# A change to a kernel

A Trainium2 kernel in raw Bass. Each change is traced through the code before it is run; then its result is given, and at the end why.

## The inputs

From the reference program:

~~~python
D_MODEL = 1024
BATCH = 1
SEQ = 1024
DEPTH = 1
DEC_BATCH = 1
DEC_SEQ = 32
PAST_LEN = 128
CHUNK = 64
Q_BLOCK = 128
RET_HEADS = 4
RET_DK = 128
RET_DV = 256
DA_HEADS = 4
DA_DK = 128
DA_DV = 256
D_FF = 2816
CONV_W = 3
PLE_DIM = 256
ROPE_THETA = 10000.0
EPS = 1e-6
RET_QK = RET_HEADS * RET_DK
RET_V = RET_HEADS * RET_DV
DA_QK = DA_HEADS * 2 * DA_DK
DA_V = DA_HEADS * DA_DV
IN_WIDTHS = (RET_QK, RET_QK, RET_V, RET_V, DA_QK, DA_QK, DA_V, D_MODEL, D_MODEL)
D_IN = sum(IN_WIDTHS)
SPLIT_IDX = [int(v) for v in np.cumsum(IN_WIDTHS)[:-1]]
kernel_name = 'hybrid_retention_diffattn_stream_step'
_drawn_inputs = setup_inputs
def setup_inputs(seed: int = 0) -> dict:
    key = jax.random.key(seed)
    ks = iter(jax.random.split(key, 32))
    def nrm(shape, scale):
        return jax.random.normal(next(ks), shape, jnp.float32) * scale
    def gain(shape):
        return 1.0 + nrm(shape, 0.02)
    return {
        'x_prompt': nrm((BATCH, SEQ, D_MODEL), 1.0),
        'x_sample': nrm((DEC_BATCH, DEC_SEQ, D_MODEL), 1.0),
        'cache_k': nrm((DEPTH, DEC_BATCH, PAST_LEN, DA_HEADS, 2, DA_DK), 1.0),
        'cache_v': nrm((DEPTH, DEC_BATCH, PAST_LEN, DA_HEADS, DA_DV), 1.0),
        'state_ret': nrm((DEPTH, DEC_BATCH, RET_HEADS, RET_DK, RET_DV), 0.3),
        'state_conv': nrm((DEPTH, DEC_BATCH, CONV_W - 1, 2 * D_FF), 1.0),
        'p_prompt': nrm((DEPTH, BATCH, SEQ, PLE_DIM), 1.0),
        'p_sample': nrm((DEPTH, DEC_BATCH, DEC_SEQ, PLE_DIM), 1.0),
        'g_mix': gain((DEPTH, D_MODEL)),
        'w_in': nrm((DEPTH, D_MODEL, D_IN), D_MODEL ** -0.5),
        'g_qn': gain((DEPTH, DA_DK)),
        'g_kn': gain((DEPTH, DA_DK)),
        'lam_q1': nrm((DEPTH, DA_DK), 0.1),
        'lam_k1': nrm((DEPTH, DA_DK), 0.1),
        'lam_q2': nrm((DEPTH, DA_DK), 0.1),
        'lam_k2': nrm((DEPTH, DA_DK), 0.1),
        'g_dnorm': gain((DEPTH, DA_DV)),
        'w_ret_br': nrm((DEPTH, RET_V, D_MODEL), RET_V ** -0.5),
        'w_da_br': nrm((DEPTH, DA_V, D_MODEL), DA_V ** -0.5),
        'w_out': nrm((DEPTH, D_MODEL, D_MODEL), D_MODEL ** -0.5),
        'g_ffn': gain((DEPTH, D_MODEL)),
        'w_up': nrm((DEPTH, D_MODEL, 2 * D_FF), D_MODEL ** -0.5),
        'conv_w': nrm((DEPTH, CONV_W, 2 * D_FF), CONV_W ** -0.5),
        'conv_b': nrm((DEPTH, 2 * D_FF), 0.02),
        'w_down': nrm((DEPTH, D_FF, D_MODEL), D_FF ** -0.5),
        'g_ple': gain((DEPTH, D_MODEL)),
        'w_ple_gate': nrm((DEPTH, D_MODEL, D_MODEL), D_MODEL ** -0.5),
        'w_ple': nrm((DEPTH, PLE_DIM, D_MODEL), PLE_DIM ** -0.5),
    }
def setup_inputs(seed=0):
    import zlib
    import numpy as np
    out = dict(_drawn_inputs(seed))
    spreads = {}
    factors = {'g_qn': 6.474, 'g_dnorm': 6.877, 'g_ffn': 2.92, 'conv_b': 4.584, 'g_ple': 8.0}
    for name, (base, spread) in spreads.items():
        noise = np.random.default_rng([zlib.crc32(name.encode()), seed]).standard_normal(out[name].shape)
        drawn = base * np.exp(spread * noise) if base else spread * noise
        out[name] = __import__('jax').numpy.asarray(drawn.astype(out[name].dtype))
    for name, factor in factors.items():
        out[name] = (out[name] * factor).astype(out[name].dtype)
    return out
~~~

## The kernel

This version passes the check below. Parts that the changes do not touch are left out, as marked.

~~~python
import math
from contextlib import ExitStack
import concourse.bass as bass
from concourse import mybir
F32 = mybir.dt.float32
F32R = mybir.dt.float32r
ALU = mybir.AluOpType
ACT = mybir.ActivationFunctionType
AX_X = mybir.AxisListType.X
P = 128
D = 1024
KT = D // P
NP = 1024
NS = 32
NT = NP + NS
PAST = 128
TILES = NP // P + 1
LAST = TILES - 1
THIRD = NT // 3
HEADS = 4
DK, DV = 128, 256
# ... lines 22 to 24 left out
UW = NT + 2 * GAP
# ... lines 26 to 31 left out
C_RQ, C_RK, C_RV, C_RG, C_DQ, C_DK, C_DV, C_GA = 0, 512, 1024, 2048, 3072, 4096, 5120, 6144
GATES = 24
FIRST = 12
# ... lines 35 to 45 left out
EARLY = 2
RET_GATE_SLOT, DIFF_GATE_SLOT = 3, 6
L_B1 = TILES
# ... lines 49 to 58 stand in the diff
    return P if i < LAST else NS
def kernel_program(nc, t):
    with ExitStack() as ctx:
# ... lines 62 to 70 left out
        a_hi = sb("a_hi", [P, KT * NT], F32R)
        a_lo_at = -(-nc.sbuf_base // 32) * 32
        a_lo = sb("a_lo", [P, KT * NT], F32R)
        a_pre = nc.alloc_sbuf_tensor_at("a_pre", [P, KT * NT], F32, offset=a_lo_at)
        full = sb("full", [P, KT * NT])
        scr = sb("scr", [P, 6 * UW])
# ... lines 77 to 84 left out
        ps = ctx.enter_context(nc.psum_tensor("ps", [P, 8, 512], F32))
        gates_d = dram("gates_d", [GATES, P, NT])
        o_d = dram("o_d", [16, P, NT])
        xt_d = dram("xt_d", [KT, P, NT])
        hid_d = dram("hid_d", [FT, P, NT])
        def ahi(k):
            return a_hi[:, k * NT:(k + 1) * NT]
        def alo(k):
            return a_lo[:, k * NT:(k + 1) * NT]
        def apre(k):
            return a_pre[:, k * NT:(k + 1) * NT]
        def x(k):
            return full[:, k * NT:(k + 1) * NT]
        def row(j, n=NT):
            return scr[:, j * UW:j * UW + n]
# ... lines 100 to 106 left out
        xin = scr[:, 0:3 * D].rearrange("p (b n) -> p b n", b=3)
        vecs = scr[:, 3 * D:3 * D + 4 * P].rearrange("p (b n) -> p b n", b=4)
        xn = scr[:, 3 * D + 4 * P:5 * D + 4 * P].rearrange("p (b n) -> p b n", b=2)
        a_pre_k = a_pre[:, :].rearrange("p (k n) -> p k n", k=KT)
        a_lo_k = a_lo[:, :].rearrange("p (k n) -> p k n", k=KT)
        a_hi_k = a_hi[:, :].rearrange("p (k n) -> p k n", k=KT)
        class Carve:
            def __init__(self, tensor, words):
                self.tensor, self.words, self.at = tensor, words, 0
            def take(self, n):
                self.at += n
                assert self.at <= self.words
                return self.tensor[:, self.at - n:self.at]
        f, s = Carve(full, KT * NT), Carve(scr, 6 * UW)
        cos = f.take(8 * 64).rearrange("p (t c) -> p t c", t=8)
        sin = f.take(8 * 64).rearrange("p (t c) -> p t c", t=8)
        gqk = f.take(2 * P).rearrange("p (g c) -> p g c", g=2)
        mask = f.take(2 * P)
# ... lines 125 to 130 stand in the diff
        rope_b = s.take(512)
        qk = s.take(2 * 512).rearrange("p (b n) -> p b n", b=2)
        e0 = s.take(1024)
        e1 = s.take(1024)
        a_w = s.take(1024)
        q_t = s.take(2 * 2 * P).rearrange("p (b m n) -> p b m n", b=2, m=2)
# ... lines 137 to 143 stand in the diff
        q_d = k_t[:, 1, 512:768].rearrange("p (b n) -> p b n", b=2)
        gate_row = scr[:, 512 + 2 * 512 + 1024:512 + 2 * 512 + 1024 + NT]
        s_p, s_s = e0[:, 0:DV], e0[:, DV:2 * DV]
        names = """const_in gain_in vec_in xt_st gain_tr gain_ev vec_tr vec_ev lam_m lam_s lam_e lam_d
            x_tr x_ev_a x_ev_d xs_done xr_done xi_done xn_done xn_tr tail_x gate_part gate_ev gate_sig a_used hid_used sq_done ssq_done ssq_bc rms_rt rms_inv g_scaled
            w_begun tail_begun pre_done hi_done lo_done w_hi_done down_hi w_split acc_done acc_free
            head_const head_in ret_proj rope_m rope_done kd_done v_done qk_tr qk_ev qd_done
            sc_done sm_done o_done kv_done state_done o_sq o_rt o_inv o_nrm ot_tr ot_ev s_out
# ... lines 152 to 157 left out
        S = {n: sem(n) for n in names.split()}
# ... lines 159 to 161 left out
        side_in = [sem(f"side_in{j}") for j in range(3)]
        hid_in = [sem(f"hid_in{j}") for j in range(len(HID_GROUPS) - 1)]
        gate_st = [sem(f"gate_st{j}") for j in range(2)]
        ot_st = [sem(f"ot_st{j}") for j in range(2)]
# ... lines 166 to 181 left out
        def side(q):
            return row(3 + q % 3) if q >= 4 else full[:, k_t_at + q * NT:k_t_at + (q + 1) * NT]
# ... lines 184 to 209 left out
        def _(sp):
# ... lines 211 to 223 left out
            for at, n, name in ((0, 8, "g_mix"), (8, 8, "g_ffn"), (16, 8, "g_ple"), (24, 2, "g_dnorm")):
                sp.dma_start(vecs[at:at + n, 0, :], t[name][0].rearrange("(r c) -> r c", c=P)).then_inc(S["gain_in"], 16)
# ... lines 226 to 244 left out
            for h in range(HEADS):
                at = (C_RQ + h * DK, C_RK + h * DK, C_RV + h * DV, C_RV + h * DV + P, gate_column(FIRST + h))
# ... lines 247 to 266 left out
            for g in range(4):
                sp.wait_ge(S["a_used"], USED_UP + -(-hid_group(g)[1] * THIRD // NT))
# ... lines 269 to 283 left out
        def _(pool):
            def split(before, j, slot, words=8 * P, others=0):
# ... lines 286 to 289 left out
                pool.tensor_scalar(hi, raw, 1.0, 0.0, ALU.mult, ALU.add).then_inc(S["w_hi_done"], 1)
# ... lines 291 to 356 left out
        def _(pe):
# ... lines 358 to 361 left out
            def bank_piece(n, slot, k, c):
                at = slice(k * NT + c * THIRD, k * NT + (c + 1) * THIRD)
# ... lines 364 to 372 left out
            def first_pair(n, slot, ready, by_thirds):
                if by_thirds:
                    for c in range(3):
                        for m in range(2):
                            for k in range(KT):
                                if m == 0:
                                    pe.wait_ge(S["lo_done"], ready + c * KT + k + 1)
# ... lines 380 to 382 left out
                else:
                    for k in range(KT):
                        pe.wait_ge(S["lo_done"], ready + k + 1)
# ... lines 386 to 398 left out
            def first_gate_third(c, tiles):
                pe.wait_ge(S["w_split"], 1)
                pe.wait_ge(S["lo_done"], tiles)
# ... lines 402 to 404 left out
            for step in range(TILES + 1):
# ... lines 406 to 413 left out
                if i >= 0:
                    pe.wait_ge(S["xn_done"], i + 1)
                    if i >= 1:
                        pe.wait_ge(S["pre_done"], i)
# ... lines 418 to 428 left out
            pe.wait_ge(S["pre_done"], TILES)
# ... lines 430 to 443 left out
            def gate_third(bank, slot, c):
                for k in range(KT):
                    at = slice(k * NT + c * THIRD, k * NT + (c + 1) * THIRD)
# ... lines 447 to 461 left out
            with pe.Fori(0, HEADS) as h:
                c9 = h * TILES
                for step in range(TILES + 4):
# ... lines 465 to 499 left out
                    if 0 <= i < TILES:
# ... lines 501 to 504 left out
                        pe.wait_ge(S["qd_done"], c9 + (i + 1))
                        if i >= 1:
# ... lines 507 to 513 stand in the diff
                        if i:
                            last = pe.matmul(out, q_d[:, i % 2, 0:r], s_p if i < LAST else s_s, start=False, stop=True)
                        last.then_inc(S["o_done"], 1)
# ... lines 517 to 519 left out
                    if 0 <= i < TILES:
                        r = rows(i)
                        pe.wait_ge(S["o_nrm"], c9 + (i + 1))
                        if i >= 1:
                            pe.wait_ge(S["ot_ev"], c9 + i)
# ... lines 525 to 528 left out
                        last.then_inc(S["ot_tr"], 1)
                pe.wait_ge(S["ot_ev"], c9 + TILES)
# ... lines 531 to 696 left out
            def down_piece(m, k):
                slot = (U_DOWN + 3 * m + k // 8) % SLOTS
                at = slice(k * THIRD, (k + 1) * THIRD)
                return three(ps[:, (m + 6) % 8, 0:THIRD], (wk(w_hi, slot, k % 8), wk(w_lo, slot, k % 8)),
                             (a_hi[:, at], a_lo[:, at]), k == 0, k == FT - 1)
            with pe.Fori(0, 3) as third:
                pe.wait_ge(S["down_free"], third * 8 + 2)
                for k in range(FT):
                    if k % 8 == 0:
                        pe.wait_ge(S["w_split"], third * 24 + (U_DOWN + 3 + k // 8 + 1))
                    pe.wait_ge(S["lo_done"], third * FT + (L_DOWN + k + 1))
# ... lines 708 to 732 left out
            def ple_transposes(b):
                for i in range(2 * b, min(2 * b + 2, TILES)):
                    r = rows(i)
                    for k in range(2):
                        at = (2 * k + i % 2) * P
# ... lines 738 to 757 left out
            def gate_product(m):
# ... lines 759 to 762 left out
                else:
                    pe.wait_ge(S["rms_rt"], 6)
                    for c in range(3):
                        for k in range(KT):
                            pe.wait_ge(S["lo_done"], L_PLE + c * KT + k + 1)
                            last = bank_piece(1, PG_SLOTS[0], k, c)
                    last.then_inc(S["acc_done"], 1)
            def ple_product(m):
# ... lines 771 to 775 left out
                for k in range(2):
                    at = k * 512 + (m % 4) * P
# ... lines 778 to 791 left out
        def _(act):
            full_k = full[:, :].rearrange("p (k n) -> p k n", k=KT)
            for step in range(TILES + 2):
# ... lines 795 to 813 left out
                if i >= 0:
                    r = rows(i)
                    act.wait_ge(S["pre_done"], i + 1)
                    act.activation(a_hi_k[:, :, i * P:i * P + r], a_pre_k[:, :, i * P:i * P + r],
                                   ACT.Copy).then_inc(S["hi_done"], 1)
            act.wait_ge(S["x_ev_a"], TILES)
            act.wait_ge(S["x_ev_d"], TILES)
            act.dma_start(xt_d.rearrange("k p n -> p k n"), full_k).then_inc(S["xt_st"], 16)
            act.wait_ge(S["lam_s"], 1)
            act.activation(lamt[:, 6:8], ps[:, 6, 0:2], ACT.Exp).then_inc(S["lam_e"], 1)
            def roots_of_means(n, before):
                for c in range(3):
                    act.wait_ge(S["ssq_bc"], before + c + 1)
                    act.activation(third_of(row(0), c), acc(n)[:, c, :], ACT.Sqrt, bias=eps[:, 0:1],
                                   scale=1.0 / D).then_inc(S["rms_rt"], 1)
            def hi_of_scaled(pre0):
                for c in range(3):
                    for k in range(KT):
                        act.wait_ge(S["pre_done"], pre0 + c * KT + k + 1)
                        act.activation(third_of(ahi(k), c), third_of(apre(k), c),
                                       ACT.Copy).then_inc(S["hi_done"], 1)
            def gate(before, j, func, ring=True):
# ... lines 836 to 838 left out
                act.activation(thirds(row(3 + j)), acc(j), func).then_inc(S["acc_free"], 1)
                act.wait_ge(S["acc_free"], before + (j + 1))
                act.dma_start(gates_d[bass.ds(before + j, 1)].rearrange("k p n -> p (k n)"), row(3 + j)).then_inc(gate_st[j], 16)
# ... lines 842 to 846 left out
            with act.Fori(4, FIRST // 2) as g:
                for j in range(2):
                    gate(g * 2, j, ACT.Copy)
# ... lines 850 to 852 left out
            act.wait_ge(S["lo_done"], TILES)
# ... lines 854 to 862 left out
                               scale=1.0 / dim[1]).then_inc(done, 1)
            with act.Fori(0, HEADS) as h:
# ... lines 865 to 870 stand in the diff
                        r = rows(i)
                        act.wait_ge(S["ret_proj"], c9 + (i + 1))
                        act.copy(v_tok[0:r, i, :], ps[0:r, i % 3, 2 * P:4 * P]).then_inc(S["v_done"], 1)
                    i = step - 1
                    if 0 <= i < TILES:
# ... lines 876 to 880 left out
                        act.copy(qk_t[:, i % 2, :].rearrange("p (m n) -> p m n", m=2)[:, :, 0:r],
                                 ps[:, 4, 0:2 * P].rearrange("p (m n) -> p m n", m=2)[:, :, 0:r]).then_inc(S["qk_ev"], 1)
                    i = step - 3
                    if 0 <= i < TILES:
                        r, b = rows(i), i % 2
                        act.wait_ge(S["o_done"], c9 + (i + 1))
                        if i >= 2:
                            act.wait_ge(S["ot_tr"], c9 + (i - 1))
# ... lines 889 to 894 left out
                        act.activation(o_n[0:r, b, :], ps[0:r, 6, 0:DV], ACT.Copy,
                                       scale=st[0:r, 4 + b:5 + b]).then_inc(S["o_nrm"], 1)
# ... lines 897 to 907 stand in the diff
                for i, s_x, name in ((LAST - 1, s_p, "ret_prompt"), (LAST, s_s, "ret_sample")):
                    act.wait_ge(S["state_done"], c9 + (i + 1))
                    act.dma_start(t[name][0, 0][bass.ds(h, 1)].rearrange("h p c -> p (h c)"), s_x).then_inc(S["s_out"], 16)
                act.wait_ge(S["acc_free"], h + (FIRST + 1))
                act.dma_start(gates_d[bass.ds(h + FIRST, 1)].rearrange("k p n -> p (k n)"), gate_row).then_inc(gate_st[0], 16)
                act.wait_ge(gate_st[0], h * 16 + (FIRST // 2 * 16 + 16))
                act.wait_ge(S["s_out"], h * 32 + 32)
                act.wait_ge(ot_st[0], h * (16 * 5) + 16 * 5)
# ... lines 916 to 926 stand in the diff
                act.dma_start(v_tok[:, TILES, :], t["cache_v"][0, 0][:, bass.ds(h, 1)].rearrange("t h d -> t (h d)")).then_inc(S["d_in"], 16)
                for step in range(DIFF_STEPS):
# ... lines 929 to 935 stand in the diff
                        act.wait_ge(S["pv_done"], c9 + (i + 1))
                        if i >= 1:
# ... lines 938 to 941 left out
                    if 0 <= i < TILES:
# ... lines 943 to 946 left out
                        for m in range(4):
                            if m == 3:
                                act.wait_ge(S["pb_done"], c9 + (i + 1))
                            bank, at = (2 * b, m * P) if m < 3 else (2 * b + 1, 0)
                            act.activation(nrm[0:r, m * P:(m + 1) * P], ps[0:r, bank, at:at + P], ACT.Square,
# ... lines 952 to 959 left out
                    if 0 <= i < TILES:
# ... lines 961 to 964 left out
                        act.copy(v_tok[0:r, i, :], ps[0:r, 2 * b + 1, P:3 * P]).then_inc(S["d_v"], 1)
                        act.wait_ge(S["d_v"], c9 + (i + 1))
                        out = t["new_v_prompt"][0, 0, i * P:(i + 1) * P] if i < LAST else t["new_v_sample"][0, 0]
                        act.dma_start(out[:, bass.ds(h, 1)].rearrange("t h d -> t (h d)"), v_tok[0:r, i, :]).then_inc(S["v_st"], 16)
                    i = step - 4
                    if 0 <= i < TILES:
                        r, b = rows(i), i % 2
                        act.wait_ge(S["do_inv"], c9 + (i + 1))
                        act.activation(o_n[0:r, b, :], ps[0:r, 7, 0:DV], ACT.Copy,
                                       scale=st[0:r, 4 + b:5 + b]).then_inc(S["do_nrm"], 1)
                    i = step - 5
                    if 0 <= i < TILES:
# ... lines 977 to 980 left out
                        for m in range(2):
                            act.activation(o_t[:, b, m, 0:r], ps[:, 7, (2 + m) * P:(2 + m) * P + r], ACT.Copy,
                                           scale=cols[:, 24 + m:25 + m]).then_inc(S["dot_ev"], 1)
                        act.wait_ge(S["dot_ev"], h * (2 * TILES) + 2 * (i + 1))
                        act.dma_start(o_d[bass.ds(h * 2 + 8, 2), :, i * P:i * P + r].rearrange("m p n -> p m n"),
                                      o_t[:, b, :, 0:r]).then_inc(dot_st[b], 16)
# ... lines 987 to 996 left out
                    if 0 <= i < TILES:
# ... lines 998 to 1000 left out
                        act.dma_start(out[:, bass.ds(h, 1)].rearrange("t h m d -> t (h m d)"), qk[0:r, b, 2 * P:4 * P]).then_inc(k_st[b], 16)
# ... lines 1002 to 1007 left out
                    for n in (2 * (step - TILES - 1), 2 * (step - TILES - 1) + 1):
                        if 0 <= n < 6:
                            wait_piece(act, h, n, S["acc_free"], S["gate_ev"])
                            out = gates_d[bass.ds(h * 2 + (A_DIFF + n // 3), 1), :, n % 3 * THIRD:(n % 3 + 1) * THIRD]
# ... lines 1012 to 1023 stand in the diff
                for sems in (k_st, dot_st):
                    act.wait_ge(sems[0], h * (16 * 5) + 16 * 5)
                    act.wait_ge(sems[1], h * (16 * 4) + 16 * 4)
# ... lines 1027 to 1051 stand in the diff
                else:
# ... lines 1053 to 1083 stand in the diff
                    load_residual(2)
                reused(k, USED_B2, A_OUT)
                act.wait_ge(S["x_add"], k + 1)
                act.activation(ahi(k), x(k), ACT.Copy).then_inc(S["hi_done"], 1)
            for m in range(7):
                act.wait_ge(S["acc_free"], A_OUT + m + 1)
                if m >= 2:
# ... lines 1091 to 1097 stand in the diff
                else:
                    act.wait_ge(S["acc_free"], A_UP)
                act.wait_ge(S["ssq_done"], 6)
                act.activation(third_of(row(1), c), third_of(x(7), c), ACT.Square).then_inc(S["sq_done"], 1)
            roots_of_means(0, 0)
            hi_of_scaled(PRE_FFN)
            def conv_input(u, n, before, free):
# ... lines 1105 to 1107 left out
                act.copy(u[:, GAP:GAP + 2 * THIRD].rearrange("p (c n) -> p c n", c=2), src[:, 0:2, :])
                act.copy(u[:, GAP + 2 * THIRD:GAP + NP], src[:, 2, 0:NP - 2 * THIRD])
                act.copy(u[:, 2 * GAP + NP:UW], src[:, 2, NP - 2 * THIRD:THIRD]).then_inc(S["acc_free"], 1)
            def silu_of(j):
                act.wait_ge(S["u_free"], j * 2 + 3)
                act.activation(row(1, CW), row(1, CW), ACT.Silu).then_inc(S["silu_done"], 1)
            def store_hidden(j):
                act.wait_ge(S["hid_done"], j + 2)
                out = hid_d[bass.ds(j, 1)].rearrange("k p n -> p (k n)")
                act.dma_start(out[:, 0:NP], row(5, NP)).then_inc(S["hid_st"], 16)
                act.dma_start(out[:, NP:NT], row(5, CW)[:, NP + GAP:CW]).then_inc(S["hid_st"], 16)
            def hi_of_hidden(g, third):
                act.wait_ge(hid_in[g], third * 16 + 16)
                for k in range(*hid_group(g)):
                    cut = slice(k * THIRD, (k + 1) * THIRD)
                    act.activation(a_hi[:, cut], a_pre[:, cut], ACT.Copy).then_inc(S["hi_done"], 1)
# ... lines 1124 to 1149 left out
            def weights_hi(third, m, following):
                for j in range(3 * m + 8, 3 * m + 11):
                    if j < 24 or following:
# ... lines 1153 to 1155 left out
                        act.activation(w_hi[:, slot, 0:words], w_raw[:, j % RAW, 0:words],
                                       ACT.Copy).then_inc(S["down_hi"], 1)
# ... lines 1158 to 1176 left out
            def ple_hi_part(b):
                act.wait_ge(S["down_done"], 24)
                act.wait_ge(S["ple_tr"], b + 1)
                act.activation(ple_part(ple_hi, b), ple_block(b), ACT.Copy).then_inc(S["ple_hi"], 1)
# ... lines 1181 to 1190 left out
            for m in range(9):
                if m < 8:
# ... lines 1193 to 1195 left out
                    act.activation(thirds(row(0)), acc(1), ACT.Sigmoid).then_inc(S["sig_done"], 1)
                if m:
# ... lines 1198 to 1200 left out
                    for part in range(3):
# ... lines 1202 to 1205 left out
                        else:
                            act.copy(y_tok[0:NS, b, LAST, :], ps[0:NS, 6, 0:P]).then_inc(S["y_ev"], 1)
# ... lines 1208 to 1215 left out
        def _(dve):
# ... lines 1217 to 1223 left out
            for step in range(TILES + 3):
                i = step
                if i < TILES:
# ... lines 1227 to 1230 left out
                    dve.tensor_scalar(xn[0:r, b, :], xin[0:r, i % 3, :], st[0:r, 4 + b:5 + b], None,
                                      ALU.mult).then_inc(S["xn_done"], 1)
# ... lines 1233 to 1236 left out
                if 0 <= i < TILES:
                    r = rows(i)
                    dve.wait_ge(S["xn_tr"], i + 1)
                    dve.tensor_tensor(a_pre_k[:, :, i * P:i * P + r],
                                      ps[:, 5:7, :].rearrange("p b (k c) -> p (b k) c", k=4)[:, :, 0:r],
                                      cols[:, 0:KT].unsqueeze(2).broadcast_to([P, KT, r]), ALU.mult).then_inc(S["pre_done"], 1)
                i = step - 3
                if 0 <= i < TILES:
                    r = rows(i)
                    at = slice(i * P, i * P + r)
                    dve.wait_ge(S["hi_done"], i + 1)
                    dve.tensor_tensor(a_lo_k[:, :, at], a_pre_k[:, :, at], a_hi_k[:, :, at].bitcast(F32),
                                      ALU.subtract).then_inc(S["lo_done"], 1)
            dve.wait_ge(S["vec_in"], 16 * 10)
            dve.tensor_tensor(lamt[:, 4:6], lamt[:, 0:2], lamt[:, 2:4], ALU.mult).then_inc(S["lam_m"], 1)
# ... lines 1252 to 1255 left out
            dve.tensor_scalar(cols[:, 24:26], cols[:, 24:26], 1.0 - LAM_INIT, None, ALU.mult).then_inc(S["vec_ev"], 1)
# ... lines 1257 to 1263 left out
            def lo_part(k, src, split0):
                dve.wait_ge(S["hi_done"], split0 + k + 1)
                dve.tensor_tensor(alo(k), src, ahi(k).bitcast(F32), ALU.subtract).then_inc(S["lo_done"], 1)
            def norm_and_split(g, split0, norms):
                pieces = [(c, k) for c in range(3) for k in range(KT)]
                for n in range(len(pieces) + 2):
                    if n < len(pieces):
                        c, k = pieces[n]
                        inv = third_of(row(0), c)
# ... lines 1273 to 1276 left out
                        dve.scalar_tensor_tensor(third_of(apre(k), c), third_of(x(k), c),
                                                 cols[:, g + k:g + k + 1], inv, ALU.mult, ALU.mult).then_inc(S["pre_done"], 1)
                    if n >= 2:
                        c, k = pieces[n - 2]
                        dve.wait_ge(S["hi_done"], split0 + n - 1)
                        dve.tensor_tensor(third_of(alo(k), c), third_of(apre(k), c), third_of(ahi(k), c).bitcast(F32),
                                          ALU.subtract).then_inc(S["lo_done"], 1)
            dve.wait_ge(S["head_const"], 5 * 16)
            dve.tensor_scalar(gqk[:, 0, :], gqk[:, 0, :], DK ** -0.5, None, ALU.mult).then_inc(S["g_scaled"], 1)
            def rotate(src, i, groups, prods, before_p, before_o, done, in_place):
# ... lines 1287 to 1291 left out
                dve.tensor_tensor(bb[:, :, 0, :], x4[:, :, 1, :], sn, ALU.mult).then_inc(prods, 1)
                dve.tensor_tensor(bb[:, :, 1, :], x4[:, :, 0, :], sn, ALU.mult).then_inc(prods, 1)
                if in_place:
                    dve.wait_ge(prods, before_p + 2)
                dve.tensor_tensor(a.rearrange("p g s c -> p (g s) c"), src.rearrange("p (g c) -> p g c", c=DK // 2),
                                  bcast(cos[0:r, ti, :], 2 * groups), ALU.mult).then_inc(prods, 1)
                dve.wait_ge(prods, before_p + 3)
                out = qk[0:r, i % 2, 0:groups * P].rearrange("p (g s c) -> p g s c", g=groups, s=2)
                dve.tensor_tensor(out[:, :, 0, :], a[:, :, 0, :], bb[:, :, 0, :], ALU.subtract).then_inc(done, 1)
# ... lines 1301 to 1307 stand in the diff
                        if c < 2:
                            dve.wait_ge(S["gate_part"], h * 2 + (c + 1))
# ... lines 1310 to 1315 left out
                    if i < TILES:
# ... lines 1317 to 1329 left out
                        dve.tensor_scalar(kd[0:r, i % 3, :], qk[0:r, i % 2, P:2 * P], hc[0:r, c:c + 1], None,
                                          ALU.mult).then_inc(S["kd_done"], 1)
                    i = step - 1
                    if 0 <= i < TILES:
# ... lines 1334 to 1337 left out
                        dve.tensor_tensor(q_d[:, i % 2, 0:r], qk_t[:, i % 2, 0:r], hc[:, P:P + r],
                                          ALU.mult).then_inc(S["qd_done"], 1)
                    i = step - 2
                    if 0 <= i < TILES:
                        r = rows(i)
                        dve.wait_ge(S["sc_done"], c9 + (i + 1))
                        dve.tensor_tensor(s_m[0:r, i % 2, 0:r], ps[0:r, 5, 0:r], hc[0:r, 0:r],
                                          ALU.mult).then_inc(S["sm_done"], 1)
                    i = step - 3
                    if 0 <= i < TILES:
# ... lines 1348 to 1351 left out
                        else:
                            s_x, c = (s_p, 2 * P + 2) if i < LAST else (s_s, 2 * P + 3)
                            dve.wait_ge(S["state_done"], c9 + i)
                            dve.scalar_tensor_tensor(s_x, s_x, hc[:, c:c + 1], ps[:, 7, 0:DV],
# ... lines 1356 to 1361 stand in the diff
                c9 = h * TILES
                for step in range(DIFF_STEPS):
# ... lines 1364 to 1371 left out
                    if step == TILES:
                        dve.wait_ge(S["dc_tr"], h + 1)
                        dve.tensor_copy(k_t[:, :, NT:NT + PAST],
# ... lines 1375 to 1396 left out
                    if 0 <= i < TILES:
# ... lines 1398 to 1401 left out
                        for m in range(4):
                            bank, at = (2 * b, m * P) if m < 3 else (2 * b + 1, 0)
                            if m == 3:
                                dve.wait_ge(S["d_v"], c9 + (i + 1))
                            dve.scalar_tensor_tensor(nrm[0:r, m * P:(m + 1) * P], ps[0:r, bank, at:at + P],
                                                     st[0:r, 36 + 4 * b + m:37 + 4 * b + m], gqk[0:r, m // 2, :],
                                                     ALU.mult, ALU.mult).then_inc(S["d_nrm"], 1)
# ... lines 1409 to 1425 left out
                    if 0 <= i < TILES:
# ... lines 1427 to 1431 left out
                        dve.tensor_tensor(r1, r1, lam[0:r, :], ALU.mult).then_inc(S["r_lam"], 1)
                        dve.wait_ge(S["r_lam"], c9 + (i + 1))
                        dve.tensor_scalar(e1[0:r, 0:keys], e1[0:r, 0:keys], r1, None, ALU.mult).then_inc(S["t_done"], 1)
# ... lines 1435 to 1439 left out
                        dve.scalar_tensor_tensor(a_w[0:r, 0:keys], e0[0:r, 0:keys], st[0:r, 32 + 2 * b:33 + 2 * b],
                                                 e1[0:r, 0:keys], ALU.mult, ALU.subtract).then_inc(S["a_done"], 1)
# ... lines 1442 to 1448 left out
                        dve.tensor_copy(q_t[:, b, :, 0:r], v4[:, 0:2, 0:r]).then_inc(S["d_ev"], 1)
                        dve.tensor_copy(k_t[:, :, i * P:i * P + r], v4[:, 2:4, 0:r]).then_inc(S["d_ev"], 1)
# ... lines 1451 to 1482 stand in the diff
                    dve.wait_ge(S["x_add"], m - 1)
                else:
                    dve.wait_ge(S["lo_done"], L_B1 + KT)
                dve.tensor_tensor(thirds(row(1 + m % 2)), acc(m), thirds(side(q)), ALU.mult).then_inc(S["acc_free"], 1)
                dve.wait_ge(S["acc_free"], A_B2 + m + 1)
                dve.tensor_tensor(x(m), x(m), row(1 + m % 2), ALU.add).then_inc(S["x_add"], 1)
            dve.wait_ge(S["x_add"], 8)
            lo_part(7, x(7), L_OUT)
# ... lines 1491 to 1497 stand in the diff
                    dve.tensor_tensor(thirds(x(m)), acc(m), thirds(side(q)), ALU.add).then_inc(S["acc_free"], 1)
                elif m == 7:
                    for c in range(3):
                        last = dve.tensor_tensor(third_of(x(7), c), acc(7)[:, c, :], third_of(side(q), c), ALU.add)
                        last.then_inc(S["tail_x" if c < 2 else "acc_free"], 1)
                if 2 <= m < 8:
                    add_squares(row(0), row(1), m, m - 2 if m > 2 else None)
            for c in range(3):
                add_squares(third_of(row(0), c), third_of(row(1), c), 8 + c, 6)
            norm_and_split(8, L_FFN, 0)
            dve.wait_ge(S["acc_free"], A_UP)
            dve.wait_ge(S["lo_done"], L_DOWN)
            dve.memset(u_g[:, 0:GAP], 0.0).then_inc(S["u_free"], 1)
            dve.memset(u_v[:, 0:GAP], 0.0).then_inc(S["u_free"], 1)
            dve.memset(row(5, 2), 0.0).then_inc(S["hid_done"], 1)
            dve.wait_ge(S["hid_done"], 1)
            dve.memset(row(5, 2), 0.0).then_inc(S["hid_st"], 32)
            def conv(j, half):
                u, c = ((u_g, row(1, CW)), (u_v, row(2, CW)))[half]
                def col(w):
                    return convc[:, w, bass.ds(j + half * FT, 1)]
                dve.wait_ge(S["u_free"], j * 2 + (half + 1))
                dve.tensor_copy(u[:, GAP + NP:2 * GAP + NP], convs[:, :, bass.ds(j + half * FT, 1)].rearrange("p w a -> p (w a)")).then_inc(S["u_pad"], 1)
                dve.wait_ge(S["acc_free"], j * 2 + (A_UP + half + 1))
                at = (3 + half) * UW + NP
                ends = scr[:, at:at + 2 * (NS + GAP)].rearrange("p (a b) -> p a b", a=2)[:, :, 0:GAP]
                dve.tensor_copy(u_last[:, bass.ds(j + half * FT, 1), :].rearrange("p a (s w) -> p (a s) w", w=GAP),
# ... lines 1525 to 1527 left out
                dve.tensor_scalar(c, u[:, 2:2 + CW], col(2), col(3), ALU.mult, ALU.add).then_inc(S["conv_t"], 1)
                dve.wait_ge(S["conv_t"], j * 4 + (2 * half + 1))
                dve.scalar_tensor_tensor(c, u[:, 1:1 + CW], col(1), c, ALU.mult, ALU.add).then_inc(S["conv_t"], 1)
                dve.wait_ge(S["conv_t"], j * 4 + (2 * half + 2))
                dve.scalar_tensor_tensor(c, u[:, 0:CW], col(0), c, ALU.mult, ALU.add).then_inc(S["u_free"], 1)
            def hidden(j):
# ... lines 1534 to 1536 left out
                dve.tensor_tensor(row(5, CW), row(1, CW), row(2, CW), ALU.mult).then_inc(S["hid_done"], 1)
            def lo_of_hidden(g, third):
                for k in range(*hid_group(g)):
                    cut = slice(k * THIRD, (k + 1) * THIRD)
                    dve.wait_ge(S["hi_done"], third * FT + (L_DOWN + k + 1))
                    dve.tensor_tensor(a_lo[:, cut], a_pre[:, cut], a_hi[:, cut].bitcast(F32),
                                      ALU.subtract).then_inc(S["lo_done"], 1)
# ... lines 1544 to 1584 left out
            for m in range(8):
# ... lines 1586 to 1589 left out
                dve.tensor_tensor(thirds(row(1)), acc(0), thirds(row(0)), ALU.mult).then_inc(S["y_mul"], 1)
                dve.wait_ge(S["y_mul"], m + 1)
                dve.tensor_tensor(x(m), x(m), row(1), ALU.add).then_inc(S["y_done"], 1)
# ... lines 1593 to 1634 left out
~~~

## The check

Each version is built for the chip and then run in the instruction-level simulator with its race detector on. The run must end, and the outputs must be finite and agree with the reference within bounds. A version can fail by a data race, a semaphore race, a deadlock, NaN or inf, wrong values, a read of memory that it has not written, or a refusal by the build. The simulator fills memory that was never written with NaN and refuses most reads of bytes that still belong to an earlier tile.

## Change 1, to the kernel above

~~~diff
--- before.py
+++ after.py
@@ -49,10 +49,11 @@
 L_B2, L_OUT, L_FFN = L_B1 + 8, L_B1 + 16, L_B1 + 24
 L_DOWN = L_FFN + 24
 L_PLE = L_DOWN + 3 * FT
-PRE_B1, PRE_FFN, PRE_PLE = TILES, TILES + 8, TILES + 32
+PRE_FFN, PRE_PLE = TILES, TILES + 24
 USED_B1, USED_B2, USED_UP = 0, 7, 14
 PG_SLOTS = (6, 7, 3)
 HID_GROUPS = (0, 3, 7, 11, 16, FT)
+Q_A, Q_GA, Q_B, Q_GB, Q_X = 0, 8, 16, 24, 32
 SSQ_DOWN = 9
 HC = 2 * P + 4
 def rows(i):
@@ -125,6 +126,7 @@
         k_t_at = f.at
         k_t = f.take(2 * (NT + PAST)).rearrange("p (m n) -> p m n", m=2)
         v_tok = f.take((TILES + 1) * DV).rearrange("p (t c) -> p t c", t=TILES + 1)
+        nrm_at = f.at
         nrm = f.take(512)
         a_t = f.take(1024).rearrange("p (b n) -> p b n", b=8)
         kc = f.take(2 * P)
@@ -137,7 +139,9 @@
         o_n = s.take(2 * DV).rearrange("p (b n) -> p b n", b=2)
         o_t = s.take(2 * DV).rearrange("p (b m n) -> p b m n", b=2, m=2)
         st = s.take(48)
-        hc = full[:, 1536 + 2368 + 2560 + 512:1536 + 2368 + 2560 + 512 + HC]
+        at = nrm_at + 256
+        gates_h = (scr[:, 3616:3616 + NT], full[:, at:at + NT])
+        hc = full[:, at + NT:at + NT + HC]
         kd = k_t[:, 0, 0:3 * P].rearrange("p (b n) -> p b n", b=3)
         s_m = k_t[:, 0, 384:640].rearrange("p (b n) -> p b n", b=2)
         qk_t = k_t[:, 1, 0:512].rearrange("p (b n) -> p b n", b=2)
@@ -507,7 +511,7 @@
                             pe.wait_ge(S["o_nrm"], c9 + i)
                             pe.wait_ge(S["state_done"], c9 + i)
                         else:
-                            pe.wait_ge(S["head_in"], h * 32 + 32)
+                            pe.wait_ge(S["head_in"], h * 64 + 64)
                         begun(i)
                         out = ps[0:r, 6, 0:DV]
                         last = pe.matmul(out, s_m[0:r, i % 2, 0:r], v_tok[0:r, i, :], start=True, stop=i == 0)
@@ -865,6 +869,8 @@
                 c9 = h * TILES
                 act.dma_start(hc, t["c_ret"][bass.ds(h, 1)].rearrange("h p c -> p (h c)")).then_inc(S["head_in"], 16)
                 act.dma_start(s_s, t["state_ret"][0, 0][bass.ds(h, 1)].rearrange("h p c -> p (h c)")).then_inc(S["head_in"], 16)
+                for m in range(2):
+                    act.dma_start(gates_h[m], gates_d[bass.ds(h * 2 + m, 1)].rearrange("k p n -> p (k n)")).then_inc(S["head_in"], 16)
                 for step in range(TILES + 4):
                     i = step
                     if i < TILES:
@@ -897,11 +903,6 @@
                     i = step - 4
                     if 0 <= i < TILES:
                         r, b = rows(i), i % 2
-                        act.wait_ge(S["ot_tr"], c9 + (i + 1))
-                        if i >= 2:
-                            act.wait_ge(ot_st[b], h * (16 * (5 - b)) + 16 * (i // 2))
-                        act.copy(o_t[:, b, :, 0:r],
-                                 ps[:, 3, 0:2 * P].rearrange("p (m n) -> p m n", m=2)[:, :, 0:r]).then_inc(S["ot_ev"], 1)
                         act.wait_ge(S["ot_ev"], c9 + (i + 1))
                         act.dma_start(o_d[bass.ds(h * 2, 2), :, i * P:i * P + r].rearrange("m p n -> p m n"),
                                       o_t[:, b, :, 0:r]).then_inc(ot_st[b], 16)
@@ -916,11 +917,9 @@
                 act.wait_ge(ot_st[1], h * (16 * 4) + 16 * 4)
             def load_side(q, src):
                 act.dma_start(side(q), src).then_inc(side_in[q % 3], 16)
-            def b1_source(q):
-                return o_d[q // 2] if q % 2 == 0 else gates_d[q // 2]
             def branch_a_hi(k):
-                act.wait_ge(S["pre_done"], PRE_B1 + k + 1)
-                act.activation(ahi(k), row(2 - k % 2), ACT.Copy).then_inc(S["hi_done"], 1)
+                act.wait_ge(side_in[(Q_A + k) % 3], 16 * ((Q_A + k) // 3 + 1))
+                act.activation(ahi(k), side(Q_A + k), ACT.Copy).then_inc(S["hi_done"], 1)
             def diff_head(h, final):
                 c9 = h * TILES
                 act.dma_start(kc, t["cache_k"][0, 0][:, bass.ds(h, 1)].rearrange("t h m d -> t (h m d)")).then_inc(S["d_in"], 16)
@@ -929,7 +928,7 @@
                     if final and step == TILES + 2:
                         act.wait_ge(S["s1_done"], HEADS * TILES)
                         for q in range(2):
-                            load_side(q, b1_source(q))
+                            load_side(q, o_d[q])
                     i = step - 4
                     if 0 <= i < TILES:
                         r, b = rows(i), i % 2
@@ -1012,12 +1011,13 @@
                             act.dma_start(out.rearrange("k p n -> p (k n)"), gate_piece(n)).then_inc(part_st[n % 2], 16)
                     if final and step == TILES + 3:
                         act.wait_ge(S["v_st"], HEADS * (16 * TILES))
-                        for q in range(2, 4):
-                            load_side(q, b1_source(q))
+                        for q in (2, 3, 6):
+                            load_side(q, o_d[q])
                 if final:
-                    load_side(4, b1_source(4))
+                    load_side(4, o_d[4])
                     act.wait_ge(S["acc_done"], GATES)
-                    branch_a_hi(0)
+                    for k in range(4):
+                        branch_a_hi(k)
                 act.wait_ge(part_st[0], h * 48 + 48)
                 act.wait_ge(part_st[1], h * 48 + 48)
                 act.wait_ge(S["v_st"], h * (16 * TILES) + 16 * TILES)
@@ -1027,25 +1027,21 @@
             with act.Fori(0, HEADS - 1) as h:
                 diff_head(h, False)
             diff_head(HEADS - 1, True)
-            load_side(5, b1_source(5))
-            for k in range(KT):
-                if k:
-                    branch_a_hi(k)
-                for q in (2 * k + 2, 2 * k + 3):
-                    if 5 < q < 16:
-                        load_side(q, b1_source(q))
+            load_side(5, o_d[5])
+            for k in range(4, KT):
+                branch_a_hi(k)
+                act.wait_ge(S["lo_done"], L_B1 + k + 1)
+                load_side(k + 3, o_d[7] if k == 4 else gates_d[k + 3])
             def sigmoid_of(q):
                 act.wait_ge(side_in[q % 3], 16 * (q // 3 + 1))
                 act.activation(side(q), side(q), ACT.Sigmoid).then_inc(S["gate_sig"], 1)
             for m in range(3):
-                load_side(16 + m, gates_d[8 + m])
-            for m in range(3):
-                sigmoid_of(16 + m)
+                sigmoid_of(Q_GA + m)
             for m in range(3, 8):
                 act.wait_ge(S["acc_free"], A_B1 + m - 2)
-                load_side(16 + m, gates_d[8 + m])
+                load_side(Q_GA + m, gates_d[8 + m])
                 if m >= 4:
-                    sigmoid_of(16 + m - 1)
+                    sigmoid_of(Q_GA + m - 1)
             def reused(k, used, done):
                 if k < KT - 1:
                     act.wait_ge(S["a_used"], used + k + 1)
@@ -1053,31 +1049,30 @@
                     act.wait_ge(S["acc_done"], done)
             def load_branch_b(k):
                 act.wait_ge(S["acc_free"], A_B1 + 6 + k)
-                load_side(24 + k, o_d[8 + k])
+                load_side(Q_B + k, o_d[8 + k])
             load_branch_b(0)
-            sigmoid_of(23)
+            sigmoid_of(Q_GA + 7)
             load_branch_b(1)
             for k in range(KT):
                 if k == 2:
                     load_branch_b(2)
                 reused(k, USED_B1, A_B2)
-                act.wait_ge(side_in[(24 + k) % 3], 16 * ((24 + k) // 3 + 1))
-                act.activation(ahi(k), side(24 + k), ACT.Copy).then_inc(S["hi_done"], 1)
+                act.wait_ge(side_in[(Q_B + k) % 3], 16 * ((Q_B + k) // 3 + 1))
+                act.activation(ahi(k), side(Q_B + k), ACT.Copy).then_inc(S["hi_done"], 1)
                 act.wait_ge(S["lo_done"], L_B2 + k + 1)
-                q = 27 + k
-                load_side(q, o_d[8 + k + 3] if q < 32 else gates_d[16 + q - 32])
+                load_side(Q_B + k + 3, o_d[8 + k + 3] if k < 5 else gates_d[16 + k - 5])
             for m in range(3):
-                sigmoid_of(32 + m)
+                sigmoid_of(Q_GB + m)
             for m in range(3, 8):
                 act.wait_ge(S["acc_free"], A_B2 + m - 2)
-                load_side(32 + m, gates_d[16 + m])
+                load_side(Q_GB + m, gates_d[16 + m])
                 if m >= 4:
-                    sigmoid_of(32 + m - 1)
+                    sigmoid_of(Q_GB + m - 1)
             def load_residual(m):
                 act.wait_ge(S["acc_free"], A_B2 + 6 + m)
-                load_side(40 + m, xt_d[m])
+                load_side(Q_X + m, xt_d[m])
             load_residual(0)
-            sigmoid_of(39)
+            sigmoid_of(Q_GB + 7)
             load_residual(1)
             for k in range(KT):
                 if k == 7:
@@ -1091,7 +1086,7 @@
                     act.wait_ge(S["ssq_done"], m - 1)
                 act.activation(row(1) if m else row(0), x(m), ACT.Square).then_inc(S["sq_done"], 1)
                 if m < 5:
-                    load_side(43 + m, xt_d[3 + m])
+                    load_side(Q_X + 3 + m, xt_d[3 + m])
             for c in range(3):
                 if c < 2:
                     act.wait_ge(S["tail_x"], c + 1)
@@ -1301,7 +1296,7 @@
                 dve.tensor_tensor(out[:, :, 1, :], a[:, :, 1, :], bb[:, :, 1, :], ALU.add).then_inc(done, 1)
             with dve.Fori(0, HEADS) as h:
                 c9 = h * TILES
-                dve.wait_ge(S["head_in"], h * 32 + 32)
+                dve.wait_ge(S["head_in"], h * 64 + 64)
                 for step in range(TILES + 4):
                     c = step - TILES - 1
                     if 0 <= c < 3:
@@ -1356,6 +1351,16 @@
                                                      ALU.mult, ALU.add).then_inc(S["state_done"], 1)
                         dve.wait_ge(S["o_rt"], c9 + (i + 1))
                         dve.reciprocal(st[0:r, 4 + b:5 + b], st[0:r, 2 + b:3 + b]).then_inc(S["o_inv"], 1)
+                    i = step - 4
+                    if 0 <= i < TILES:
+                        r, b = rows(i), i % 2
+                        dve.wait_ge(S["ot_tr"], c9 + (i + 1))
+                        if i >= 2:
+                            dve.wait_ge(ot_st[b], h * (16 * (5 - b)) + 16 * (i // 2))
+                        for m in range(2):
+                            last = dve.tensor_tensor(o_t[:, b, m, 0:r], ps[:, 3, m * P:m * P + r],
+                                                     gates_h[m][:, i * P:i * P + r], ALU.mult)
+                        last.then_inc(S["ot_ev"], 1)
                 dve.wait_ge(S["ot_ev"], c9 + TILES)
             dve.wait_ge(S["g_scaled"], 1)
             with dve.Fori(0, HEADS) as h:
@@ -1451,32 +1456,25 @@
                 dve.wait_ge(S["dot_ev"], h * (2 * TILES) + 2 * TILES)
                 dve.wait_ge(part_st[0], h * 48 + 48)
                 dve.wait_ge(part_st[1], h * 48 + 48)
-            for k in range(KT + 1):
-                if k < KT:
-                    for q in (2 * k, 2 * k + 1):
-                        dve.wait_ge(side_in[q % 3], 16 * (q // 3 + 1))
-                    if k >= 2:
-                        dve.wait_ge(S["lo_done"], L_B1 + k - 1)
-                    dve.tensor_tensor(row(2 - k % 2), side(2 * k), side(2 * k + 1), ALU.mult).then_inc(S["pre_done"], 1)
-                if k:
-                    lo_part(k - 1, row(2 - (k - 1) % 2), L_B1)
+            for k in range(KT):
+                lo_part(k, side(Q_A + k), L_B1)
             for m in range(8):
                 if m == 7:
                     for k in range(2):
-                        lo_part(k, side(24 + k), L_B2)
-                q = 16 + m
+                        lo_part(k, side(Q_B + k), L_B2)
+                q = Q_GA + m
                 dve.wait_ge(S["gate_sig"], m + 1)
                 dve.wait_ge(S["acc_done"], A_B1 + m + 1)
                 dve.tensor_tensor(thirds(x(m)), acc(m), thirds(side(q)), ALU.mult).then_inc(S["acc_free"], 1)
             for k in range(2, KT):
-                lo_part(k, side(24 + k), L_B2)
+                lo_part(k, side(Q_B + k), L_B2)
             for m in range(8):
                 if m == 7:
                     for k in range(7):
                         if k == 0:
                             dve.wait_ge(S["x_add"], 7)
                         lo_part(k, x(k), L_OUT)
-                q = 32 + m
+                q = Q_GB + m
                 dve.wait_ge(S["gate_sig"], 8 + m + 1)
                 dve.wait_ge(S["acc_done"], A_B2 + m + 1)
                 if m >= 2:
@@ -1491,7 +1489,7 @@
             dve.wait_ge(S["lo_done"], L_OUT + KT)
             for m in range(9):
                 if m < 8:
-                    q = 40 + m
+                    q = Q_X + m
                     dve.wait_ge(side_in[q % 3], 16 * (q // 3 + 1))
                     dve.wait_ge(S["acc_done"], A_OUT + m + 1)
                 if m < 7:
~~~

### Trace

1. Hunks in diff order.
 - Constants: `PRE_B1` goes; `PRE_FFN, PRE_PLE = TILES, TILES + 24`; `Q_A..Q_X` = 0, 8, 16, 24, 32.
 - Carving: `nrm_at`, `gates_h` in `scr` and `full`, `hc` moved.
 - PE: `head_in` threshold 64 per head.
 - ACT head start: two more loads from `gates_d`, on `head_in`.
 - ACT step-4: the bank 3 copy into `o_t` goes, the store stays.
 - `branch_a_hi` reads `side(k)` directly; `b1_source` goes.
 - Final diff head: loads q = 0, 1, then 2, 3, 6, then 4; four hi parts.
 - After it: q = 5, then k = 4..7 with loads 7..10; later queue numbers drop by 8.
 - DVE: `head_in` 64, a step-4 product from bank 3 into `o_t`, B1 lo parts straight from `side`.

2. Addresses in `full`: cos and sin end at 1024, `gqk` at 1280, `mask` at 1536, so `k_t_at` = 1536. `k_t` takes 2368 (to 3904), `v_tok` 2560 (to 6464), so `nrm_at` = 6464. The old `hc` began at 6976. Now `at` = 6720, `gates_h[1]` = 6720:7776 and `hc` = 7776:8036, inside 8448. They cover the upper half of `nrm`, `a_t` (6976:8000) and 36 words of `kc` (8000:8256). `a_t` and `kc` serve the diff heads. The `kc` load is issued after ACT waited on the last `state_done`, behind DVE's last `hc` read. Whether retention touches `nrm` above 256 rests on left-out lines.

3. Addresses in `scr`: `e0` 1536:2560, `e1` 2560:3584, `a_w` 3584:4608, `q_t` 4608:5120, `o_n` to 5632, `o_t` to 6144. `gate_row` is 2560:3616 and `gates_h[0]` is 3616:4672, adjacent without overlap. No printed retention line uses `a_w` or `q_t`; the scratch in `rotate` is left out.

4. Do the early gate stores still read this area, and are gates 0..7 in DRAM? `gate` stores from `row(3)` = 3180:4236 and `row(4)` = 4240:5296, both under `gates_h[0]`. The waits at 836 to 838 and 850 to 852 are left out. Retention already overwrote `row(4)` words through `o_n` at 5120 and `row(3)` words through `gate_row`, so those stores had to be drained by some wait before those writes; its exact place is not printed. The pairing is right: the old product used `o_d[k]` with `gates_d[k]`, and head h stores `o_d[2h+m]`, now times `gates_d[2h+m]`.

5. `head_in`: four DMAs of 16 per head. Head 0 waits for 64, head 3 for 256 = 3*64+64. Both printed waiters changed. All four completions are demanded, so no partial count matters. Reloading at head h+1 follows ACT's waits on `ot_st` of 80 and 64 per head. Those stores follow `ot_ev`, which follows DVE's last `gates_h` read.

6. Product: `o_t[:, b, m, 0:r]` from `ps[:, 3, m * P:m * P + r]` and `gates_h[m][:, i * P:i * P + r]`. It has one PSUM input, one SBUF input and an SBUF output, all F32 and 128 partitions from 0, which the Trainium skill's PSUM page permits. Tile 8 has r = 32, columns 1024:1056. The increment sits on the m = 1 product; the skill's PSUM page calls the VectorE queue strict FIFO, and the m = 0 product is ahead of it.

7. `o_t` reuse: i = 2 waits `ot_st[0]` ≥ 16, i = 8 waits for 64 (b = 0); i = 3 waits `ot_st[1]` ≥ 16. The next store of a slot is issued only after the new `ot_ev`, so one store per slot is in flight. Tiles 0 and 1 of the next head have no such wait, but `head_in` closes it: ACT issues those loads after seeing `ot_st` complete.

8. Can DVE waiting for `ot_tr` cycle? At step s DVE handles tile s-4 last. Earlier in the step it gave rope s, `qd` s-1, `sm` s-2, `state_done` s-3 and `o_inv` s-3. PE's transpose of tile s-4 needs `o_nrm` of s-4 (ACT step s-1) and `ot_ev` of s-5 (DVE step s-1). PE's output matmul for s-3 needs `state_done` of s-4. ACT reaches its `ot_ev` wait only after `o_nrm` of s-3. At s = 4 DVE waits for tile 0; at s = 12 for tile 8. No printed wait points to a later step. PE's final `ot_ev` wait guards bank 3 against its next user.

9. Early side loads. Sides 0..3 lie in `full` at 1536, 2592, 3648 and 4704, ending at 5760, guarded as before by `s1_done` and `v_st`. The new one is q = 6 into `row(3)` = 3180:4236, over `e1` and `a_w`, at step 12. Is tile 8 still using them? At that step ACT's block `i = step - 4` has i = 8 and waits `pv_done` for all nine tiles. PV needs the transposed `a_w`, which needs DVE's read of `e1`. This closes it for these two buffers. The address of `gate_piece` is left out; pieces begin at step 10, when the last tiles still need `e1`, so a place there is unlikely.

10. Semaphore sharing: issue order is 0, 1, 2, 3, 6, 4, 5, 7, so `side_in[0]` gets 0, 3, 6, `side_in[1]` gets 1, 4, 7 and `side_in[2]` gets 2, 5, 8. The thresholds 16, 32, 48 match. Could q = 3 or 6 meet the wait of 16 meant for q = 0? The Trainium skill's DMA page warns that two DMAs in flight on one semaphore can do that on silicon. The base had q = 0 and q = 3 on `side_in[0]` with no printed completion wait between, and was accepted; q = 6 deepens this. It stays a risk, not fully closed.

11. B1 tail. k = 4 reads `row(4)` after 32 on `side_in[1]`; after its lo part, q = 7 refills `row(4)`. k = 5 frees `row(5)` for q = 8 (`gates_d[8]`), k = 6 frees `row(3)` for q = 9, k = 7 frees `row(4)` for q = 10. Sigmoids wait 48, 64, 64, matching the load counts. q = 11 goes to `row(5)` after `acc_free` A_B1+1, when q = 8 was consumed.

12. Later numbers: q = 16 uses `row(4)`, last q = 13, freed at A_B1+6. q = 24 takes `gates_d[16]` at k = 5; q = 32 uses `row(5)`, last q = 29, freed at A_B2+6. The shift of 8 is uniform among printed users.

13. B1 splits: ACT sees the load, writes `ahi(k)` and raises `hi_done`; DVE's `lo_part` waits for that, then reads the same side. `ahi(0..3)` are written after `acc_done` 24. `x(0)` is overwritten only after all lo parts. `pre_done` loses 8 increments and both later bases drop by 8.

14. No printed line fails. The riskiest new access is the load of q = 6 over `e1` and `a_w`, closed by `act.wait_ge(S["pv_done"], c9 + (i + 1))` at i = 8. Residual risks are hidden retention scratch, the gate-piece address and the shared `side_in[0]`. A pass is the forecast.

Verdict before the run: it passes the check (chance of passing: 79 in 100).

### Result

The version failed with a semaphore race.

~~~text
SemaphoreRace: Activation (I-10183) waits for semaphore $231 side_in0 >= 32, which can be met by Activation (I-10166) (incremented it to 32) and also by Activation (I-10167) (incremented it to 48): on hardware the wait may pass after either.
~~~

## Trying a fix

Step 10 found it: I-10166 and I-10167 are the adjacent loads q = 3 and q = 6, raising `side_in0` to 32 and 48. `branch_a_hi(3)` waits for 32. The repair must issue q = 6 after that wait; after `load_side(5, o_d[5])` this holds.

~~~diff
--- before.py
+++ after.py
@@ -1012,5 +1012,5 @@
                     if final and step == TILES + 3:
                         act.wait_ge(S["v_st"], HEADS * (16 * TILES))
-                        for q in (2, 3, 6):
+                        for q in (2, 3):
                             load_side(q, o_d[q])
                 if final:
@@ -1029,4 +1029,5 @@
             diff_head(HEADS - 1, True)
             load_side(5, o_d[5])
+            load_side(6, o_d[6])
             for k in range(4, KT):
                 branch_a_hi(k)
~~~

ACT now issues q = 6 only after `branch_a_hi(3)` has waited for 32, so its increment cannot meet that wait. The total on `side_in[0]` stays 48 before k = 6, and q = 9 still follows that use. Writing `row(3)` later only makes its earlier readers more surely finished. The pairs q = 0, 3 and q = 1, 4 keep their base issue order. A fault further on may have been hidden, but a pass is likely. Chance of passing: 84 in 100.

The patched version passed the check.

The pass confirms that ordering q = 6 behind the wait for 32 cures the fault; the version was not run on a chip. "Step 10 found it" is too generous: that step tested only "the wait of 16 meant for q = 0". "must issue q = 6 after that wait" is too strong: after q = 3's completion suffices. Given up is q = 6's early issue; q = 0, 3 and q = 1, 4 show no such printed order.

## Why change 1 failed

An increment that a wait did not count is safe when ordered after the wait or after the increments it counted. The message bears this out, and the Trainium skill's DMA page gives the ground: engines finish independently. Before the change, q = 6 followed `branch_a_hi(2)`, hence DVE's product 1 and its wait for q = 3. On a chip ACT could copy stale bytes of `side(3)` into `ahi(3)`.

The trace in hindsight. Step 10 came close and missed. It listed "0, 3, 6" on `side_in[0]` and cited the right warning, but asked only about "the wait of 16 meant for q = 0" and never tested the wait for 32 in `branch_a_hi(3)`. It then leaned on the base having q = 0 and q = 3 unseparated, though the base did not have 3 and 6 that way: `pre_done` ordered q = 6 behind DVE's wait for q = 3. The change removed that chain, and both the old and the new lines are printed.

Step 13's "ACT sees the load" is therefore false for k = 3, and the printed lines do not establish it for k = 0 and k = 1. Step 14's "No printed line fails" is false too, and its riskiest access was judged on buffer reuse alone. The q = 0 and q = 3 risk named in step 10 remains in the patched version as far as the printed lines show, and so does the like one for q = 1 and q = 4, which the base also had. The check reported neither, which is no proof for a chip.

To carry over. When a change moves a DMA load earlier on a rotating semaphore, check for every wait on it that each increment the wait does not count is ordered after that wait or after the increments it does count. Final totals and free destination bytes do not show this.
